# A change to a kernel

A Trainium2 kernel in Tile. Each change is traced through the code before it is run; then its result is given, and at the end why.

## The inputs

From the reference program:

~~~python
D_MODEL = 1024
BATCH = 1
SEQ = 1024
DEPTH = 1
CHUNK = 64
EPS = 1e-6
SSD_WIDTH = D_MODEL
SSD_HEAD_DIM = 64
SSD_HEADS = SSD_WIDTH // SSD_HEAD_DIM
SSD_GROUPS = 2
SSD_STATE = 128
SSD_CONV = 4
SSD_XBC = SSD_WIDTH + 2 * SSD_GROUPS * SSD_STATE
SC_WIDTH = D_MODEL
SC_GROUPS = 16
SC_CONV = 3
MIX_WIDTH = SSD_WIDTH + SC_WIDTH
IN_SIZES = (SSD_WIDTH, SSD_XBC, SSD_HEADS, SC_WIDTH, SC_WIDTH, SC_WIDTH)
IN_COLS = SSD_WIDTH + SSD_XBC + SSD_HEADS + 3 * SC_WIDTH
FFN_HIDDEN = 2816
FFN_CONV = 3
DT_MIN = 0.001
DT_MAX = 0.1
kernel_name = "hybrid_ssd_shortconv_adaln_block"
_first_inputs = setup_inputs
_narrow_inputs = setup_inputs
~~~

The reference program's inputs, by name, type and shape:

~~~text
x: float32 [1, 1024, 1024]
c: float32 [1, 1024]
w_ada: float32 [1, 1024, 6144]
b_ada: float32 [1, 6144]
norm1_w: float32 [1, 1024]
w_in: float32 [1, 1024, 5648]
ssd_conv_w: float32 [1, 4, 1536]
ssd_conv_b: float32 [1, 1536]
dt_bias: float32 [1, 16]
a_log: float32 [1, 16]
d_skip: float32 [1, 16]
ssd_norm_w: float32 [1, 1024]
sc_conv_w: float32 [1, 3, 1024]
sc_norm_w: float32 [1, 1024]
w_out: float32 [1, 2048, 1024]
norm2_w: float32 [1, 1024]
w_up: float32 [1, 1024, 5632]
ffn_conv_w: float32 [1, 3, 5632]
ffn_conv_b: float32 [1, 5632]
w_down: float32 [1, 2816, 1024]
final_norm_w: float32 [1024]
~~~

## The kernel

This version passes the check below. Parts that the changes do not touch are left out, as marked.

~~~python
from contextlib import ExitStack
import numpy as np
import concourse.bass as bass
import concourse.tile as tile
from concourse import mybir
from concourse._compat import with_exitstack
F32 = mybir.dt.float32
F32R = mybir.dt.float32r
I32 = mybir.dt.int32
AF = mybir.ActivationFunctionType
ALU = mybir.AluOpType
P = 128
T = 1024
D = 1024
ND = D // P
NT = T // P
NH = 16
HD = 64
NF = 22
EPS = 1e-6
CH = NT * NH
V_N1, V_CW, V_CB, V_SW, V_SN, V_YN, V_N2 = 0, 8, 56, 68, 92, 100, 108
V_FW, V_FB, V_C, V_BA = 116, 248, 292, 300
NV = 348
C_ID, C_CC, C_IN, C_SU, C_ON, C_SEL, C_SI = 0, 128, 256, 384, 512, 640, 672
NC = 688
@with_exitstack
def block_kernel(ctx: ExitStack, tc: tile.TileContext, x, crow, w_adat, w_m, w_z, w_dt,
                 w_out, w_up, w_down, vecs, rows, fnw, consts, out):
    nc = tc.nc
    PSUM = bass.MemoryType.PSUM
    left, right = "left", "right"
    pc = ctx.enter_context(tc.tile_pool(name="pc", bufs=1, side=left))
    ph = tc.alloc_tile_pool(name="ph", bufs=32, side=left)
    pw = tc.alloc_tile_pool(name="pw", bufs=4, side=left)
    pt = tc.alloc_tile_pool(name="pt", bufs=4, side=left)
    psm = ctx.enter_context(tc.tile_pool(name="psm", bufs=2, side=right))
    pd = ctx.enter_context(tc.tile_pool(name="pd", bufs=1, space=bass.MemoryType.DRAM))
    pg = ctx.enter_context(tc.tile_pool(name="pg", bufs=2, space=PSUM))
    ps = ctx.enter_context(tc.tile_pool(name="ps", bufs=4, space=PSUM))
    uid = [0]
    def nm(s):
        uid[0] += 1
        return f"{s}{uid[0]}"
    def big():
        return pg.tile([P, T], F32, tag="pg", name=nm("pg"))
    def bank():
        return ps.tile([P, 512], F32, tag="ps", name=nm("ps"))
    def hhalf(dt=F32R):
        return ph.tile([P, 512], dt, tag="H", name=nm("H"))
    def hpage():
        return hhalf(), hhalf()
    def small(dt=F32):
        return psm.tile([P, 512], dt, tag="sm", name=nm("sm"))
    def tpage(dt=F32):
        return pt.tile([P, T], dt, tag="T", name=nm("T"))
    def halves(page):
        return page[:, 0:512], page[:, 512:]
    def rawpage():
        return pw.tile([P, 1024], F32, tag="raw", bufs=3, name=nm("raw"))
    vec = pc.tile([P, NV], F32, name="vec")
    cst = pc.tile([P, NC], F32, name="cst")
    rw = pc.tile([P, 3, NH], F32, name="rw")
    ident = cst[:, C_ID:C_ID + P]
    ones = cst[:, C_ON:C_ON + P]
    def col(i):
        return vec[:, i:i + 1]
    def rsqrt(src, n, inv, space=None):
        def t_():
            return space.pop() if space else pc.tile([P, n], F32, tag=f"rs{n}", bufs=8,
                                                     name=nm("rs"))
# ... lines 72 to 86 left out
        return y
    def split(hi, lo, src, scale=None, eng=None):
        if scale is None:
            nc.scalar.activation(hi, src, AF.Copy)
            (eng or nc.vector).tensor_tensor(lo, src, hi.bitcast(F32), op=ALU.subtract)
        else:
            nc.scalar.activation(hi, src, AF.Copy, scale=scale)
            nc.vector.scalar_tensor_tensor(lo, src, scale, hi.bitcast(F32), op0=ALU.mult,
                                           op1=ALU.subtract)
    def mm3(o, ah, al, bh, bl, start, stop):
        nc.tensor.matmul(o, ah, bh, start=start, stop=False)
        nc.tensor.matmul(o, ah, bl, start=False, stop=False)
        nc.tensor.matmul(o, al, bh, start=False, stop=stop)
    def gemm_ct(w, hT, lT):
        o = big()
        wh = w[0].rearrange("p (k c) -> p k c", c=P)
        wl = w[1].rearrange("p (k c) -> p k c", c=P)
        for hf in range(2):
            s = slice(hf * 512, hf * 512 + 512)
            for k in range(ND):
                mm3(o[:, s], wh[:, k, :], wl[:, k, :], hT[k][hf], lT[k][hf],
                    k == 0, k == ND - 1)
        return o
    def load_w(src, fold=None, pool=None):
        raw = rawpage()
        nc.sync.dma_start(raw, src)
        if fold is not None:
            r2 = raw.rearrange("p (k c) -> p k c", c=512)
            nc.vector.tensor_tensor(r2, r2, fold.unsqueeze(1).to_broadcast([P, 2, 512]),
                                    op=ALU.mult)
        pool = pool or pw
        h = pool.tile([P, 1024], F32R, tag="wh", bufs=None if pool is pw else 2, name=nm("wh"))
        l = pool.tile([P, 1024], F32R, tag="wl", bufs=None if pool is pw else 2, name=nm("wl"))
        split(h, l, raw)
        return h, l
    def crow_in(t):
        nc.sync.dma_start(t, crow.partition_broadcast(P))
        nc.scalar.activation(t, t, AF.Silu)
        return t
    def mod_tile(name):
        return pc.tile([P, ND], F32, name=name)
    def mod_sum(t, sec, k, cr, raw=None):
        raw = rawpage() if raw is None else raw
        nc.sync.dma_start(raw, w_adat[sec * ND + k])
        nc.vector.scalar_tensor_tensor(raw, raw, 1.0, cr, op0=ALU.mult, op1=ALU.mult,
                                       accum_out=t[:, k:k + 1])
    def mod_shift(t, k, n, sec):
        b = V_BA + sec * ND + k
        nc.vector.tensor_tensor(t[:, k:k + n], t[:, k:k + n], vec[:, b:b + n], op=ALU.add)
    def mod_scale(t, k, n, sec, nv):
        mod_shift(t, k, n, sec)
        nc.vector.scalar_tensor_tensor(t[:, k:k + n], t[:, k:k + n], 1.0,
                                       vec[:, nv + k:nv + k + n], op0=ALU.add, op1=ALU.mult)
    def gate_out(t, sec):
        mod_shift(t, 0, ND, sec)
        o = bank()
        nc.tensor.transpose(o[:ND, 0:P], t, ident)
        gt = pc.tile([ND, P], F32, tag="gt", name=nm("gt"))
        nc.scalar.activation(gt, o[:ND, 0:P], AF.Copy)
        gd = pd.tile([D], F32, name=nm("gd"))
        nc.sync.dma_start(gd.rearrange("(k p) -> k p", p=P), gt)
        return gd
    px = tc.alloc_tile_pool(name="px", bufs=1, side=right)
    X = px.tile([P, NT, D], F32, name="X")
    a1 = tc.alloc_tile_pool(name="a1", bufs=1, side=left)
    ssq = pc.tile([P, NT], F32, name="ssq")
    A1c, sh1 = mod_tile("A1c"), mod_tile("sh1")
    b1p = mod_tile("b1p")
    def bcpage():
        return a1.tile([P, T], F32, tag="BC", bufs=4, name=nm("bc"))
    def mod1(k):
        mod_sum(A1c, 1, k, cr, bcpage())
        nc.vector.tensor_scalar(A1c[:, k:k + 1], A1c[:, k:k + 1], b1p[:, k:k + 1], col(V_N1 + k),
                                op0=ALU.add, op1=ALU.mult)
        mod_sum(sh1, 0, k, cr, bcpage())
        nc.gpsimd.tensor_tensor(sh1[:, k:k + 1], sh1[:, k:k + 1], col(V_BA + k), op=ALU.add)
    def xload(q):
        for c in range(q * 4, q * 4 + 4):
            nc.sync.dma_start(X[:, c, :], x[c * P:(c + 1) * P, :])
    def xnorm(q):
        for c in range(q * 4, q * 4 + 4):
            junk = a1.tile([P, D], F32, tag="seg", bufs=2, name=nm("junk"))
# ... lines 169 to 174 left out
        for i in range(4):
            c = q * 4 + i
            if i % 2:
                nc.scalar.activation(X[:, c, :], X[:, c, :], AF.Copy, scale=r[:, i:i + 1])
            else:
                nc.vector.tensor_scalar(X[:, c, :], X[:, c, :], r[:, i:i + 1], None, op0=ALU.mult)
# ... lines 181 to 183 left out
    nc.sync.dma_start(vec, vecs)
    nc.gpsimd.tensor_scalar(b1p, vec[:, V_BA + ND:V_BA + 2 * ND], 1.0, None, op0=ALU.add)
    xnorm(0)
    mod1(0)
# ... lines 188 to 195 left out
    def gpart(j, k, q):
        s = slice(q * 512, q * 512 + 512)
        ks = slice(k * P, (k + 1) * P)
        mm3(g8[j][:, s], w8[j][0][:, ks], w8[j][1][:, ks], hT[k][q], lT[k][q],
            k == 0, k == ND - 1)
    for k in range(ND):
# ... lines 202 to 204 left out
        for q in range(2):
            s = slice(q * 512, q * 512 + 512)
            o = bank()
            for i in range(4):
                nc.tensor.transpose(o[:, i * P:(i + 1) * P],
# ... lines 210 to 214 left out
        if k == 0:
# ... lines 216 to 218 left out
            wdr = a1.tile([P, ND, NH], F32, tag="cb", bufs=2, name="wdr")
# ... lines 220 to 222 left out
    for k in range(ND):
        for q in range(2):
            gpart(1, k, q)
    odt = [bank(), bank()]
    for k in range(ND):
        for q in range(2):
# ... lines 229 to 233 left out
    px = tc.alloc_tile_pool(name="px2", bufs=4, side=right, reuse_waits="tile")
    def xquarter(dt=F32):
        return px.tile([P, 4, 512], dt, tag="xq", name=nm("xq"))
    xq = [[xquarter(), xquarter()] for g in range(2)]
    def xv(c, g):
        return xq[g][c // 4][:, c % 4, :]
    dts = a1.tile([2 * NH, T], F32, tag="seg", bufs=2, name="dts")
    for hf in range(2):
        nc.vector.tensor_copy(dts[:, hf * 512:hf * 512 + 512], odt[hf][:2 * NH, :])
    o = bank()
    for c in range(NT):
        nc.tensor.matmul(o[:, c * NH:(c + 1) * NH], dts[:, c * P:(c + 1) * P],
                         cst[:2 * NH, C_SI:C_SI + NH], start=True, stop=True)
    def sm(name):
        return pc.tile([P, CH], F32, name=name)
    def hb(a):
        return a.unsqueeze(1).to_broadcast([P, NT, NH])
    def v3(a):
        return a.rearrange("p (c h) -> p c h", h=NH)
    dt, ccv, Ein, Dec, Cd = sm("dt"), sm("ccv"), sm("Ein"), sm("Dec"), sm("Cd")
    aneg = pc.tile([P, NH], F32, name="aneg")
# ... lines 255 to 272 left out
    nc.vector.tensor_tensor(v3(ac), v3(dt), hb(aneg), op=ALU.mult)
    o = bank()
    for i, cc in enumerate((C_CC, C_IN, C_SU, C_ON)):
        nc.tensor.matmul(o[:, i * P:(i + 1) * P], cst[:, cc:cc + P], ac, start=True, stop=True)
    nc.vector.tensor_copy(ccv, o[:, 0:P])
    ncv = sm("ncv")
    nc.vector.tensor_scalar(ncv, o[:, 0:P], -1.0, None, op0=ALU.mult)
    for i, d in ((1, Ein), (2, Dec), (3, Cd)):
        nc.scalar.activation(d, o[:, i * P:(i + 1) * P], AF.Exp)
    o = bank()
    nc.tensor.transpose(o[:, 0:P], ccv, ident)
    nc.scalar.activation(ccT, o[:, 0:P], AF.Copy)
    ccd = pd.tile([CH * P], F32, name="ccd")
    nc.sync.dma_start(ccd.rearrange("(p t) -> p t", t=P), ccT)
    B = [None, None]
    Cm = [None, None]
    def to_time(t, j):
        for q in range(2):
            o = bank()
            for i in range(4):
                c = q * 4 + i
                nc.tensor.transpose(o[:, i * P:(i + 1) * P], t[:, c * P:(c + 1) * P], ident)
            nc.scalar.activation(xq[j // 4][q][:, :, j % 4 * P:(j % 4 + 1) * P],
                                 o.rearrange("p (c d) -> p c d", d=P), AF.Copy)
    late = []
    def flush():
        while late:
            late.pop(0)()
# ... lines 301 to 317 left out
    NQ = NF // 2
    tdn = [[pd.tile([P, T], F32, name=f"tdn{i}{q}") for q in range(2)] for i in range(NQ)]
    def sub(o, i0, i1, eng=None):
        (eng or nc.vector).tensor_tensor(o, i0, i1, op=ALU.subtract)
    def combine(i, src, dst, pages):
        pages0 = pages
        if i % 2 == 0 or pages:
            pages = pages or [a1.tile([P, T], F32, tag="seg", bufs=2, name=nm("cmb")) for q in range(2)]
            (a, c), (b, d) = [halves(t) for t in pages]
            io = [(t, slice(0, T), q) for q, t in enumerate(pages)]
        else:
            a, b, c = [a1.tile([P, 512], F32, tag="st", bufs=3, name=nm("cmb")) for q in range(3)]
            d = a1.tile([P, 512], F32, tag="xd", bufs=1, name=nm("cmb"))
            io = [(t, slice(h * 512, h * 512 + 512), q) for t, h, q in
                  ((a, 0, 0), (b, 0, 1), (d, 1, 1), (c, 1, 0))]
        for t, s, q in io:
            nc.sync.dma_start(t, src[q][:, s])
        eng = nc.gpsimd if pages0 else None
        sub(a, b, a, eng)
        sub(b, d, b)
        sub(d, d, a, eng)
        sub(c, c, d)
        for t, s, q in io:
            nc.sync.dma_start(dst[q][:, s], t)
    tout = [[pd.tile([P, T], F32, name=f"tout{i}{q}") for q in range(2)] for i in range(8)]
    cmb = list(range(NQ + 8))
    tmv = [[pd.tile([P, T], F32, name=f"tmv{k}{q}") for q in range(2)] for k in range(4)]
    def whole(o, k, q):
        nc.vector.tensor_tensor(o, hT[k][q].bitcast(F32), lT[k][q].bitcast(F32), op=ALU.add)
    def combine_h(k):
        a, b = halves(tpage())
        c, d = small(), small()
        whole(a, k, 1)
# ... lines 351 to 359 left out
    def combine_w(i, pages=None):
        w, t = (w_out, tout[i]) if i < 8 else (w_down, tdn[i - 8])
        m = i if i < 8 else i - 8
        combine(i, [w[0, m], w[1, m]], t, pages)
    g1, g2 = mod_tile("g1"), mod_tile("g2")
    NCMB = (1, 1, 2, 1, 2, 1, 2, 1, 2, 1)
# ... lines 366 to 374 left out
    def ssd(c, g):
# ... lines 376 to 378 left out
        seg = a1.tile([P, 8, P], F32, tag="seg", bufs=2, name=nm("seg"))
        nc.sync.dma_start(seg.rearrange("p h t -> p (h t)"),
                          ccd[i0 * P:(i0 + 8) * P].partition_broadcast(P))
        nc.vector.tensor_tensor(seg, seg, ccv[:, i0:i0 + 8].unsqueeze(2).to_broadcast([P, 8, P]),
                                op=ALU.min)
        for h in range(8):
            nc.scalar.activation(seg[:, h, :], seg[:, h, :], AF.Exp,
                                 bias=ncv[:, i0 + h:i0 + h + 1])
        o = bank()
        nc.tensor.matmul(o[:, 0:P], B[g][:, cs], Cm[g][:, cs], start=True, stop=True)
        nc.tensor.transpose(o[:, P:2 * P], B[g][:, cs], ident)
        cb = a1.tile([P, P], F32, tag="cb", bufs=2, name=nm("cb"))
        nc.vector.tensor_tensor(cb, o[:, 0:P], cst[:, C_IN:C_IN + P], op=ALU.mult)
        bt = a1.tile([P, P], F32, tag="bt", bufs=2, name=nm("bt"))
        nc.scalar.activation(bt, o[:, P:2 * P], AF.Copy)
        nc.vector.tensor_tensor(seg, seg, cb.unsqueeze(1).to_broadcast([P, 8, P]),
                                op=ALU.mult)
        def hv(a):
            return a.rearrange("p (h d) -> p h d", d=HD)
        def hc(a):
            return a[:, i0:i0 + 8].unsqueeze(2).to_broadcast([P, 8, HD])
        xd = a1.tile([P, 512], F32, tag="xd", bufs=1, name=nm("xd"))
        nc.vector.tensor_tensor(hv(xd), hv(xg), hc(dt), op=ALU.mult)
        y = bank()
        for h in range(8):
            nc.tensor.matmul(y[:, h * HD:(h + 1) * HD], seg[:, h, :],
                             xd[:, h * HD:(h + 1) * HD], start=True, stop=True)
        nc.gpsimd.tensor_tensor(hv(xg), hv(xg),
                                rw[:, 2, g * 8:g * 8 + 8].unsqueeze(2).to_broadcast(
                                    [P, 8, HD]), op=ALU.mult)
        nc.vector.tensor_tensor(xg, y, xg, op=ALU.add)
        if c > 0:
            yo = bank()
            nc.tensor.matmul(yo, Cm[g][:, cs], state[g], start=True, stop=True)
            tp = small()
            nc.vector.tensor_tensor(hv(tp), hv(yo), hc(Ein), op=ALU.mult)
            nc.vector.tensor_tensor(xg, xg, tp, op=ALU.add)
        if c < NT - 1:
            dx = small()
            nc.gpsimd.tensor_tensor(hv(dx), hv(xd), hc(Dec), op=ALU.mult)
            so = bank()
            nc.tensor.matmul(so, bt, dx, start=True, stop=True)
            ns = a1.tile([P, 512], F32, tag="st", bufs=3, name=nm("st"))
            if c == 0:
                nc.scalar.activation(ns, so, AF.Copy)
            else:
                nc.gpsimd.tensor_tensor(hv(ns), hv(state[g]), hc(Cd), op=ALU.mult)
                nc.vector.tensor_tensor(ns, so, ns, op=ALU.add)
            state[g] = ns
    flush()
    npage = [0]
    cur = [None]
    pv = [None]
    wts = {}
    def w_half():
        if cur[0] is None:
            n = npage[0]
            npage[0] += 1
            pool, nb = (pv[0], 1) if pv[0] and n % 5 == 4 else (pw, None)
            h, l = [pool.tile([P, 1024], F32R, tag=t, bufs=nb, name=nm(t)) for t in ("wh", "wl")]
            cur[0] = (h[:, 512:], l[:, 512:])
            return h[:, 0:512], l[:, 0:512]
        r, cur[0] = cur[0], None
        return r
    def prep(p, srcs, s3_tile, two, sums, early=None):
        rg, rv = rawpage(), rawpage()
        W = wts[p] = {}
        nc.sync.dma_start(rg, srcs[0])
        nc.sync.dma_start(rv, srcs[1])
        a11, a12 = halves(rg)
        a21, a22 = halves(rv)
        s3 = []
        def sp(name, src, eng=early):
            def f():
                W[name] = w_half()
                split(W[name][0], W[name][1], src if src is not None else s3[0], eng=eng)
            return f
        def sub3():
            s3.append(s3_tile())
            sums.tensor_tensor(s3[0], a11, a21, op=ALU.subtract)
        def tt(o, i0, i1, op):
            return lambda: sums.tensor_tensor(o, i0, i1, op=op)
        first = [sp("A11", a11, None)] + ([sp("A12", a12, None)] if two else [])
        rest = [sub3, tt(a21, a21, a22, ALU.add), tt(a11, a21, a11, ALU.subtract),
                sp("S2", a11), sp("S1", a21), sp("S3", None)]
        if not two:
            rest.append(sp("A12", a12))
        rest += [sp("A22", a22), tt(a12, a12, a11, ALU.subtract), sp("S4", a12)]
        if p == ("s", 0):
            rest[5:] = rest[7:] + rest[5:7]
        return first + rest
    spairs = []
    for j in range(0, 8, 2):
        spairs += [(20 + j, 28 + j), (21 + j, 29 + j), (12 + j, 13 + j)]
    NS = len(spairs)
    def prep_s(p):
        return prep(("s", p), [w_m[i] for i in spairs[p]],
                    lambda: psc[0].tile([P, 512], F32, tag="t3", bufs=1, name=nm("s3")), p < 2,
                    nc.gpsimd if p > 3 else nc.vector)
    psc = [None]
    grow = pc.tile([P, D], F32, name="grow")
    yss = pc.tile([P, 2 * NT], F32, name="yss")
    A2c, sh2 = mod_tile("A2c"), mod_tile("sh2")
    ysd = [pd.tile([P, T], F32, name=f"ysd{j}") for j in range(8)]
    OPS = {n: [None] * 4 for n in ("B11", "B21", "T1", "T2", "T3", "T4", "B22")}
    def load_grow(gd):
        nc.sync.dma_start(grow, gd.partition_broadcast(P))
    def ssd_norm(g):
        r = rsqrt(yss[:, g * NT:(g + 1) * NT], NT, 1.0 / 512)
        for c in range(NT):
            nc.vector.tensor_scalar(xv(c, g), xv(c, g), r[:, c:c + 1], None, op0=ALU.mult)
    def ssd_tile(j, t):
        g, js = j // 4, slice(j % 4 * P, (j % 4 + 1) * P)
        for q in range(2):
            o = bank()
            for i in range(4):
                nc.tensor.transpose(o[:, i * P:(i + 1) * P], xv(q * 4 + i, g)[:, js], ident)
            nc.scalar.activation(t[:, q * 512:q * 512 + 512], o, AF.Copy, scale=col(V_YN + j))
        nc.sync.dma_start(ysd[j], t)
    def pair_ops(k, raw, h, l):
        nc.sync.dma_start(raw, tmv[k][0])
        split(h, l, raw)
        for i, n in enumerate(("T2", "T1")):
            OPS[n][k] = h[:, i * 512:i * 512 + 512], l[:, i * 512:i * 512 + 512]
    def quarter_pages():
        t = xquarter(F32R).rearrange("p a b -> p (a b)")
        return t[:, 0:T], t[:, T:]
    for g in range(2):
        wz = [load_w(w_z[g, i]) for i in range(4)]
        for tg in range(4):
            for i in range(2):
                ssd(tg * 2 + i, g)
            os_ = halves(big())
            for k in range(ND):
                wh = wz[k // 2][0][:, (k % 2) * 512:(k % 2) * 512 + 512]
# ... lines 514 to 525 left out
            if g == 1:
                if tg == 0:
                    ssd_norm(0)
                if tg in (1, 2):
                    for j in (2 * tg - 2, 2 * tg - 1):
                        ssd_tile(j, rawpage())
            if cmb and tg < 3:
                combine_w(cmb.pop(0), [rawpage(), rawpage()])
            if g == 0 and tg < 2:
                pair_ops(3 * tg, rawpage(), tpage(F32R), tpage(F32R))
            if g == 1 and tg == 2:
                pair_ops(1, rawpage(), *quarter_pages())
                pair_ops(2, rawpage(), *quarter_pages())
                w0 = prep_s(0)
    a1.release()
    psc[0] = tc.alloc_tile_pool(name="psc", bufs=1, side=left, reuse_waits="tile")
    def sc_page(tag, bufs):
        return psc[0].tile([P, T], F32, tag=tag, bufs=bufs, name=nm(tag))
    def add(o, i0, i1):
        nc.vector.tensor_tensor(o, i0, i1, op=ALU.add)
    def prod(o, wname, bname, p, start, stop, ks=range(4)):
        w, b_ = wts[p][wname], OPS[bname]
        for k in ks:
            s = slice(k * P, (k + 1) * P)
            mm3(o, w[0][:, s], w[1][:, s], b_[k][0], b_[k][1], start and k == 0,
                stop and k == 3)
    def prod_to(wname, bname, p):
        o = bank()
        prod(o, wname, bname, p, True, True)
        return o
    nxt = []
    def take(n):
        for _ in range(min(n, len(nxt))):
            nxt.pop(0)()
    for k in range(4):
        OPS["B11"][k] = hT[k][0], lT[k][0]
        OPS["B21"][k] = hT[k + 4][0], lT[k + 4][0]
        OPS["B22"][k] = hT[k + 4][1], lT[k + 4][1]
    std = pd.tile([16, T], F32, name="std")
    rd = pd.tile([16, T], F32, name="rd")
    sel = pc.tile([P, 32], F32R, name="sel")
    nc.vector.tensor_copy(sel, cst[:, C_SEL:C_SEL + 32])
    yd = [pd.tile([P, T], F32, name=f"yd{j}") for j in range(8)]
    def stats(j, q, tile):
        s = slice(q * 512, q * 512 + 512)
        t = []
        def squares():
            sq = psc[0].tile([P, 512], F32, tag="sq", bufs=3, name=nm("sq"))
            nc.scalar.activation(sq, acs[j][:, s], AF.Square)
            t.extend([sq, tile(F32R), tile(F32R)])
            split(t[1], t[2], sq)
        def sums():
            o = bank()
            nc.tensor.matmul(o[:32, :], sel, t[1], start=True, stop=False)
            nc.tensor.matmul(o[:32, :], sel, t[2], start=False, stop=True)
            d = t[0] if tile is small else tile(F32)
            nc.scalar.activation(d[:2, :], o[:2, :], AF.Copy)
            nc.scalar.dma_start(std[2 * j:2 * j + 2, s], d[:2, :])
        return squares, sums
    stq = []
    def stat():
        if stq and stq[0][0] is None:
            stq.pop(0)[1]()
        if stq:
            f = stq[0]
            f[0]()
            stq[0] = (None, f[1])
    def sc_stats(j0, j1, pg_):
        n = (j1 - j0) * 16
        st, *space = [pg_[:n, i * P:(i + 1) * P] for i in range(4)]
        nc.sync.dma_start(st, std[2 * j0:2 * j1].rearrange("g (c t) -> (g c) t", t=P))
        r = rsqrt(st, P, 1.0 / 64, space)
        nc.sync.dma_start(rd[2 * j0:2 * j1].rearrange("g (c t) -> (g c) t", t=P), r)
    def uts(tag):
        return psc[0].tile([P, 512], F32, tag=tag, bufs=1, name=nm(tag))
    acs = {}
    def pair_s(p, g, v):
        if p % 3 < 2:
# ... lines 604 to 606 left out
            ac = acs[j] = sc_page("ac", 3)
            nc.scalar.activation(ac, v, AF.Copy, scale=w[2])
            for i in (1, 2):
                nc.vector.scalar_tensor_tensor(ac[:, i:], v[:, :T - i], w[2 - i], ac[:, i:],
                                               op0=ALU.mult, op1=ALU.add)
            return
        for i, f in enumerate((g, v)):
            j = p // 3 * 2 + i
            nc.vector.tensor_tensor(acs[j], f, acs[j], op=ALU.mult)
            nc.sync.dma_start(yd[j], acs[j])
            stq.extend([stats(j, q, small if p < NS - 1 else hhalf) for q in range(2)])
    for tag, n, w in (("ac", 3, T), ("v", 1, T), ("u", 1, 512), ("t3", 1, 512), ("u2", 1, 512),
                      ("u3", 1, 512)):
        psc[0].tile([P, w], F32, tag=tag, bufs=n, name=nm("r"))
    k0, k1 = ("s", 0), ("s", 1)
    with tc.high_priority(offset=100):
        for f in w0:
            f()
        p1 = prod_to("A11", "B11", k0)
        u = uts("u")
        nc.scalar.activation(u, p1, AF.Copy)
        p2 = prod_to("A12", "B21", k0)
        gs = big()
        add(gs[:, 0:512], p2, u)
        p6 = prod_to("S2", "T2", k0)
        u2, u3 = uts("u2"), uts("u3")
# ... lines 633 to 637 left out
        raw = sc_page("ac", 3)
# ... lines 639 to 651 left out
    add(gs[:, 512:], p3, u3)
    nxt = prep_s(1)
    take(2)
    p1 = prod_to("A11", "B11", k1)
    u = uts("u")
    nc.scalar.activation(u, p1, AF.Copy)
    p2 = prod_to("A12", "B21", k1)
    gs1 = big()
    add(gs1[:, 0:512], p2, u)
    for j, t in enumerate(tpages):
        ssd_tile(4 + j, t)
    take(4)
    for k, raw in ((0, traw[2]), (1, traw[3])):
# ... lines 665 to 679 left out
    def mod_half(t, sec, k):
        if k == 0:
            hs[0] = pc.tile([P, 2, ND], F32, tag="hs", bufs=2, name=nm("hs"))
        for q in range(2):
            s, w = slice(q * 512, q * 512 + 512), small()
            nc.sync.dma_start(w, w_adat[sec * ND + k][:, s])
            nc.vector.scalar_tensor_tensor(w, w, 1.0, cr[:, s], op0=ALU.mult, op1=ALU.mult,
                                           accum_out=hs[0][:, q, k:k + 1])
        if k == ND - 1:
            add(t, hs[0][:, 0, :], hs[0][:, 1, :])
    for p in range(1, NS):
        k0 = ("s", p)
        nxt = prep_s(p + 1) if p + 1 < NS else []
        g_, v_ = gs, v
        gs = big() if p > 1 else gs1
        if p > 1:
            p1 = prod_to("A11", "B11", k0)
        pair_s(p - 1, g_, v_)
        if p > 1:
            u = uts("u")
            nc.scalar.activation(u, p1, AF.Copy)
        if p > 1:
            p6 = prod_to("S2", "T2", k0)
# ... lines 703 to 718 left out
        if p > 1:
            p2 = prod_to("A12", "B21", k0)
            add(gs[:, 0:512], p2, u)
        stat()
        take(2)
# ... lines 724 to 736 left out
        if p == NS - 2:
            sc_stats(0, 6, rawpage())
    pair_s(NS - 1, gs, v)
    mod_scale(A2c, 0, ND, 4, V_N2)
    mod_shift(sh2, 0, ND, 3)
    Y = [None] * 16
    pys = [None]
    def yhalf(dt=F32):
        return pys[0].tile([P, 512], dt, tag="ys", name=nm("ys"))
    for j in range(8):
        Y[j] = [hhalf(F32), hhalf(F32)]
    def ssd_load(q):
        for j in range(8):
            nc.sync.dma_start(Y[j][q], ysd[j][:, q * 512:q * 512 + 512])
# ... lines 751 to 754 left out
    pys[0] = tc.alloc_tile_pool(name="pys", bufs=16, side=left, reuse_waits="tile")
    for j in range(8):
        Y[8 + j] = [yhalf(), yhalf()]
    def sc_pair(i, q):
        rt, s = halves(tpage()), slice(q * 512, q * 512 + 512)
        for h in range(2):
            j = 2 * i + h
            y = Y[8 + j][q]
            nc.sync.dma_start(y, yd[j][:, s])
            for g in range(2):
                nc.sync.dma_start(rt[h][g * 64:(g + 1) * 64, :],
                                  rd[2 * j + g, s].partition_broadcast(64))
            nc.vector.scalar_tensor_tensor(y, y, col(V_SN + j), rt[h], op0=ALU.mult, op1=ALU.mult)
    def sw_operands(Y, load, eng=None):
        def m1(i):
            return Y(i)[0], load(i, 0, 0), []
        def m2(i):
            gl, gr, vl, vr = Y(i)
            return vl, load(i, 0, 1), [lambda: sub(gl, gl, gr, eng), lambda: add(gr, gr, vr)]
        def m5(i):
            gl, gr, vl, vr = Y(i)
            return gr, load(i, 2, 0), [lambda: sub(gr, vr, gl)]
        def m6(i):
            gl, gr, vl, vr = Y(i)
            return gr, load(i, 3, 1), [lambda: sub(vl, vl, gr, eng)]
        def m3(i):
            return Y(i)[2], load(i, 1, 1), []
        def m7(i):
            return Y(i)[0], load(i, 3, 0), []
        def m4(i):
            return Y(i)[3], load(i, 2, 1), []
        return m1, m2, m5, m6, m3, m7, m4
    def acc_banks():
        return list(halves(big())) + [bank(), bank()]
    def operand(f, i, ring, eng=None):
        h, l = ring()
        a, w, after = f(i)
        split(h[:, 0:512], l[:, 0:512], a)
        split(h[:, 512:], l[:, 512:], w, eng=eng)
        for g in after:
            g()
        return h[:, 0:512], l[:, 0:512], h[:, 512:], l[:, 512:]
    def dmm(o, c, op, start, stop):
        ah, al, bh, bl = op
        cs = slice(c * P, (c + 1) * P)
        mm3(o, ah[:, cs], al[:, cs], bh, bl, start, stop)
    later = []
    def defer(n):
        for _ in range(min(n, len(later))):
            later.pop(0)()
    def product(f, n, ring, o=None, i0=0, i1=None, pops=1, eng=None):
        o = o or acc_banks()
        for i in range(i0, n if i1 is None else i1):
            op = operand(f, i, ring, eng)
            for c in range(4):
                dmm(o[c], c, op, i == 0, i == n - 1)
            defer(pops)
        return o
    nring = [0]
    wq = [None]
    def ring_o():
        n = nring[0]
        nring[0] += 1
        if n % 3 == 0:
            return tpage(F32R), tpage(F32R)
        return [pw.tile([P, T], F32R, tag=t, name=nm(t)) for t in ("wh", "wl")]
    NM2 = 3
    quarters = [(i, 0, 0) for i in range(7)] + [(i, 0, 1) for i in range(NM2)] + [(7, 0, 0)]
    quarters += [(i, 0, 1) for i in range(NM2, 8)]
    for page, half in ((2, 0), (3, 1), (1, 1), (3, 0), (2, 1)):
        quarters += [(i, page, half) for i in range(8)]
    ahead = []
    def fetch():
        if not quarters:
            return
        i, page, half = quarters.pop(0)
        if wq[0] is None:
            t, wq[0] = halves(rawpage())
        else:
            t, wq[0] = wq[0], None
        src = w_out[page, i] if page < 2 else tout[i][page - 2]
        nc.sync.dma_start(t, src[:, half * 512:half * 512 + 512])
        ahead.append(t)
    def load_o(i, page, half):
        fetch()
        return ahead.pop(0)
    def Yo(i):
        return Y[2 * i] + Y[2 * i + 1]
    m1, m2, m5, m6, m3, m7, m4 = sw_operands(Yo, load_o)
    def gate(t, c, hf):
        s = slice(hf * 512, hf * 512 + 512)
        nc.vector.tensor_tensor(t, t, grow[:, s], op=ALU.mult)
        add(xa[c][:, s], xa[c][:, s], t)
    def hset():
        return [hhalf(F32) for c in range(4)]
    for j, f in enumerate(stq):
        later += [f[1]] + [lambda j=j: sc_pair(j, 0)] * (j < 3)
    for _ in range(4):
        fetch()
    later += [lambda: ssd_load(1), lambda: sc_stats(6, 8, pgs)]
    pgs = hhalf(F32)
    o = product(m1, 8, ring_o, i1=7, pops=2, eng=nc.gpsimd)
    later += [lambda: sc_pair(3, 0)] + [lambda i=i: sc_pair(i, 1) for i in range(4)]
    o2 = product(m2, 8, ring_o, i1=NM2, eng=nc.gpsimd)
    op = operand(m1, 7, ring_o)
    for c in range(4):
        dmm(o[c], c, op, False, True)
    px.release()
    pxa = tc.alloc_tile_pool(name="pxa", bufs=1, side=right, reuse_waits="tile")
    xa = [pxa.tile([P, D], F32, name=f"xa{c}") for c in range(NT)]
    later += [lambda c=c: nc.sync.dma_start(xa[c], x[c * P:(c + 1) * P, :]) for c in range(NT)]
    acc = hset()
    for c in range(4):
        nc.scalar.activation(acc[c], o[c], AF.Copy)
    o = product(m2, 8, ring_o, o2, NM2, eng=nc.gpsimd)
    c11 = hset()
    for c in range(4):
        add(c11[c], o[c], acc[c])
    later += [lambda: None] * 2 + [lambda c=c: gate(c11[c], c, 0) for c in range(4)]
    o = product(m5, 8, ring_o)
    u4 = hset()
    for c in range(4):
        nc.scalar.activation(u4[c], o[c], AF.Copy)
    o = product(m6, 8, ring_o)
    for c in range(4):
        add(acc[c], o[c], acc[c])
        add(u4[c], u4[c], acc[c])
    o = product(m3, 8, ring_o)
    c12 = hset()
    for c in range(4):
        add(c12[c], o[c], u4[c])
    x2d = [pd.tile([P, D], F32, name=f"x2d{c}") for c in range(NT)]
    def x_norm(c):
        nc.sync.dma_start(x2d[c], xa[c])
        sq = pc.tile([P, 2], F32, tag="sq1", bufs=4, name=nm("sq1"))
        junk = small()
        for hf in range(2):
            nc.scalar.activation(junk, xa[c][:, hf * 512:hf * 512 + 512], AF.Square,
                                 accum_out=sq[:, hf:hf + 1])
        nc.vector.tensor_tensor(sq[:, 0:1], sq[:, 0:1], sq[:, 1:2], op=ALU.add)
        r = rsqrt(sq[:, 0:1], 1, 1.0 / D)
        xn[c] = xa[0] if c == NT - 1 else xa[c]
        if c < NT - 1:
            nc.scalar.activation(xn[c], xa[c], AF.Copy, scale=r)
        else:
            nc.scalar.activation(xn[c][:, 0:512], xa[c][:, 0:512], AF.Copy, scale=r)
            nc.vector.tensor_scalar(xn[c][:, 512:], xa[c][:, 512:], r, None, op0=ALU.mult)
    def f_tile(q, k):
        o = bank()
        for i in range(4):
            nc.tensor.transpose(o[:, i * P:(i + 1) * P], xn[4 * q + i][:, k * P:(k + 1) * P], ident)
        f = yhalf()
        nc.scalar.activation(f, o, AF.Identity, scale=A2c[:, k:k + 1], bias=sh2[:, k:k + 1])
        return f
    xn = [None] * NT
    f0, f1 = [None] * ND, [None] * ND
    def half0(k):
        f0[k] = f_tile(0, k)
        o = OPS["B11" if k < 4 else "B21"]
        o[k % 4] = hpage()
        split(o[k % 4][0], o[k % 4][1], f0[k])
    for c in range(4):
        later += [lambda c=c: gate(c12[c], c, 1), lambda c=c: x_norm(c)]
    o = product(m7, 8, ring_o)
    for c in range(4):
        add(acc[c], o[c], acc[c])
        add(u4[c], o[c], u4[c])
    later += [lambda k=k: half0(k) for k in range(8)]
    for c in range(4):
        later += [lambda c=c: gate(u4[c], c + 4, 1), lambda c=c: gate(acc[c], c + 4, 0)]
    NL = 4
    o4 = product(m4, 8, ring_o, i1=8 - NL, pops=3)
    ops = [operand(m4, i, ring_o) for i in range(8 - NL, 8)]
    defer(len(later))
    npage[0] = 0
    def prep_u(p):
        def s3_tile():
            if p == 0:
                return s3_first
            return pv[0].tile([P, 512], F32, tag="t3", bufs=1, name=nm("s3"))
        return prep(p, [w_up[2 * p], w_up[2 * p + 1]], s3_tile, p < 2,
                    nc.gpsimd if p > 1 else nc.vector, nc.gpsimd if p == 0 else None)
    w0 = prep_u(0)
    u_first, s3_first = halves(rawpage())
    for f in w0[:5]:
        f()
    w0 = w0[5:]
    for c in range(4):
        for i in range(NL):
            dmm(o4[c], c, ops[i], False, i == NL - 1)
        t = hhalf(F32)
        nc.vector.tensor_tensor(t, o4[c], grow[:, 0:512], op=ALU.mult)
        add(xa[c + 4][:, 0:512], xa[c + 4][:, 0:512], t)
        with tc.high_priority(offset=60):
            x_norm(c + 4)
    load_grow(gd2)
    nput = [0]
    def f1_tiles(k):
        f1[k] = f_tile(1, k)
        f1[k + 4] = f_tile(1, k + 4)
    def put(name, k, src, eng=None):
        n = nput[0]
        nput[0] += 1
        if n < 8:
            d = hpage()
        elif n < 12:
            d = halves(tpage(F32R))
        elif n == 15:
            d = small(F32R), small(F32R)
        else:
            d = yhalf(F32R), yhalf(F32R)
        OPS[name][k] = d
        split(d[0], d[1], src, eng=eng)
    for f in w0:
        f()
    p6, p5 = halves(big())
    G = {0: big()}
    p7 = G[0][:, 0:512]
    p1 = bank()
    prod(p1, "A11", "B11", 0, True, True)
    nc.scalar.activation(u_first, p1, AF.Copy)
    f1_tiles(0)
    f1_tiles(1)
    p2 = bank()
    prod(p2, "A12", "B21", 0, True, True)
    f1_tiles(2)
    f1_tiles(3)
    pxa.release()
    for k in range(4):
        t3 = small()
        with tc.high_priority(offset=60):
            sub(f0[k], f1[k], f0[k])
            sub(t3, f1[k + 4], f1[k])
            sub(f1[k], f1[k + 4], f0[k])
            put("T2", k, f1[k])
            put("T1", k, f0[k])
            put("T3", k, t3)
        prod(p6, "S2", "T2", 0, True, True, [k])
        prod(p5, "S1", "T1", 0, True, True, [k])
        prod(p7, "S3", "T3", 0, True, True, [k])
    for k in range(4):
        sub(f0[k + 4], f0[k + 4], f1[k], nc.gpsimd)
        put("T4", k, f0[k + 4], nc.gpsimd)
        put("B22", k, f1[k + 4], nc.gpsimd)
    pv[0] = tc.alloc_tile_pool(name="pv", bufs=1, side=right, reuse_waits="tile")
    hd = [pd.tile([P, T], F32, name=f"hd{p}") for p in range(NF - 1)]
    def utile(tag):
        return pv[0].tile([P, 512], F32, tag=tag, bufs=1, name=nm(tag))
    cv = {}
    def conv_in(g, j):
        t = pv[0].tile([P, T], F32, tag="cv", bufs=3, name=nm("cv"))
        nc.scalar.activation(t, g, AF.Identity, scale=col(V_FW + 88 + j), bias=col(V_FB + j))
        return t
    def conv_taps(t, g, j):
        for i in (1, 2):
            nc.vector.scalar_tensor_tensor(t[:, i:], g[:, :T - i], col(V_FW + (2 - i) * 44 + j),
                                           t[:, i:], op0=ALU.mult, op1=ALU.add)
    def gate_end(p):
        g = G[p]
        cv[p, 0] = conv_in(g, p)
        take(2)
        conv_taps(cv[p, 0], g, p)
        nc.scalar.activation(cv[p, 0], cv[p, 0], AF.Silu)
    def pair_end(p):
        last = p == NF - 1
        o = hp_tile(p) if last else cv[p, 1]
        nc.vector.tensor_tensor(o, cv[p, 0], cv[p, 1], op=ALU.mult)
        if not last:
            nc.sync.dma_start(hd[p], o)
    def prod1(p):
        p1 = bank()
        prod(p1, "A11", "B11", p, True, True)
        return p1
    def copy1(p1):
        u = utile("u")
        nc.scalar.activation(u, p1, AF.Copy)
        return u
    def prod2(p):
        p2 = bank()
        prod(p2, "A12", "B21", p, True, True)
        return p2
    early_ops = []
    def early_operand(i):
        def load():
            raw = rawpage()
            nc.sync.dma_start(raw[:, 0:512], hd[2 * i][:, 0:512])
            nc.sync.dma_start(raw[:, 512:], w_down[0, i, :, 0:512])
            early_ops.append([raw])
        def sp(j):
            def f():
                h, l = w_half()
                split(h, l, early_ops[i][0][:, j * 512:j * 512 + 512])
                early_ops[i] += [h, l]
            return f
        load()
        return [sp(0), sp(1)]
    u = u_first
    for p in range(NF):
        nxt = prep_u(p + 1) if p + 1 < NF else sum(map(early_operand, range(3)), [])
        if p:
            G[p] = big()
            if p > 1:
                p1 = prod1(p)
            gate_end(p - 1)
            if p > 1:
                u = copy1(p1)
            p6 = bank()
            prod(p6, "S2", "T2", p, True, True)
        u2, u3 = utile("u2"), utile("u3")
        add(u2, p6, u)
        take(3)
        if p:
            pair_end(p - 1)
            take(1)
            p5, p7 = bank(), bank()
            prod(p5, "S1", "T1", p, True, True)
            prod(p7, "S3", "T3", p, True, True)
        v = pv[0].tile([P, T], F32, tag="v", bufs=1, name=nm("v"))
        add(u3, p7, u2)
        add(v[:, 512:], p5, u3)
        add(u2, p5, u2)
        take(2)
        if p > 1:
            p2 = prod2(p)
        add(G[p][:, 0:512], p2, u)
        if p == 0:
            u, p2 = copy1(prod1(1)), prod2(1)
        p4 = bank()
        prod(p4, "A22", "T4", p, True, True)
        add(v[:, 0:512], p4, u3)
        cv[p, 1] = conv_in(v, NF + p)
        take(2)
        conv_taps(cv[p, 1], v, NF + p)
        p3 = bank()
        prod(p3, "S4", "B22", p, True, True)
        add(G[p][:, 512:], p3, u2)
        take(20)
    NE = len(early_ops)
    o = acc_banks()
    for i in range(NE):
        for c in range(4):
            dmm(o[c], c, early_ops[i][1:], i == 0, False)
    pys[0].release()
    pt.release()
    pw.release()
    ph.release()
    pl = ctx.enter_context(tc.tile_pool(name="pl", bufs=1, side=left, reuse_waits="tile"))
    def load_d(i, page, half):
        if first:
            return first.pop()
        t = pl.tile([P, 512], F32, tag="wr", bufs=6, name=nm("wr"))
        src = w_down[page, i] if page < 2 else tdn[i][page - 2]
        nc.sync.dma_start(t, src[:, half * 512:half * 512 + 512])
        return t
    def ring():
        return [pl.tile([P, T], F32R, tag="ring", bufs=12, name=nm("rg")) for i in range(2)]
    hp = {}
    def hp_tile(k):
        hp[k] = pl.tile([P, T], F32, name=f"hp{k}")
        return hp[k]
    def load_hid(k):
        if k < NF - 1:
            nc.sync.dma_start(hp_tile(k), hd[k])
    def L(k):
        return hp[k][:, 0:512]
    def R(k):
        return hp[k][:, 512:]
    first = []
    first.append(load_d(NE, 0, 0))
    acc = [pl.tile([P, 512], F32, name=f"acc{c}") for c in range(4)]
    def Yd(i):
        for k in (2 * i, 2 * i + 1):
            if k not in hp:
                load_hid(k)
        return L(2 * i), R(2 * i), L(2 * i + 1), R(2 * i + 1)
    m1, m2, m5, m6, m3, m7, m4 = sw_operands(Yd, load_d)
    def m1(i):
        load_hid(2 * i)
        return L(2 * i), load_d(i, 0, 0), []
    def gate_t4(i):
        def f():
            t = R(2 * i)
            nc.sync.dma_start(t, tdn[i][0][:, 512:])
            nc.vector.tensor_tensor(t, t, grow[:, 0:512], op=ALU.mult)
        return f
    def m4(i):
        return R(2 * i + 1), R(2 * i), []
    later += [lambda: None] * 4 + [lambda: gate_end(NF - 1), lambda: pair_end(NF - 1)]
    o = product(m1, NQ, ring, o, NE)
    for c in range(4):
        nc.scalar.activation(acc[c], o[c], AF.Copy)
    pv[0].release()
    pr_ = ctx.enter_context(tc.tile_pool(name="pr", bufs=1, side=right, reuse_waits="tile"))
    o = product(m2, NQ, ring)
    def xtile(c, hf):
        t = pr_.tile([P, 512], F32, tag="xt", bufs=2, name=nm("xt"))
        nc.sync.dma_start(t, x2d[c][:, hf * 512:hf * 512 + 512])
        return t
    sq = pc.tile([P, 2, NT], F32, name="sqf")
    def gated(t, c, hf):
        xt = xtile(c, hf)
        nc.vector.tensor_tensor(t, t, grow[:, hf * 512:hf * 512 + 512], op=ALU.mult)
        nc.vector.tensor_tensor(t, t, xt, op=ALU.add)
    def squared(t, c, hf, junk=None):
        junk = small() if junk is None else junk
        nc.scalar.activation(junk, t, AF.Square, accum_out=sq[:, hf, c:c + 1])
        nc.vector.tensor_tensor(t, t, fw[:, hf * 512:hf * 512 + 512], op=ALU.mult)
    res = {}
    def finish(n0, n1):
        n = n1 - n0
        r = pc.tile([P, n], F32, tag=f"rf{n}", bufs=2, name=nm("rf"))
        nc.vector.tensor_tensor(r, sq[:, 0, n0:n1], sq[:, 1, n0:n1], op=ALU.add)
        r = rsqrt(r, n, 1.0 / D)
        for i in range(n):
            c = n0 + i
            ri = r[:, i:i + 1]
            lt, rt = res[c, 0], res[c, 1]
            nc.scalar.activation(lt, lt, AF.Copy, scale=ri)
            nc.sync.dma_start(out[c * P:(c + 1) * P, 0:512], lt)
            if c >= 4:
                nc.vector.tensor_scalar(rt, rt, ri, None, op0=ALU.mult)
            else:
                nc.scalar.activation(rt, rt, AF.Copy, scale=ri)
            nc.sync.dma_start(out[c * P:(c + 1) * P, 512:], rt)
    fw = pr_.tile([P, D], F32, name="fw")
    nc.sync.dma_start(fw, fnw.partition_broadcast(P))
    for c in range(4):
        res[c, 0] = pr_.tile([P, 512], F32, name=f"y{c}")
        add(res[c, 0], o[c], acc[c])
    def rest(c):
        def f():
            xt, t = xtile(c + 4, 0), acc[c]
            nc.vector.tensor_tensor(t, t, grow[:, 0:512], op=ALU.mult)
            add(t, t, xt)
        return f
    def done(c, hf):
        def f():
            gated(res[c, hf], c, hf)
            squared(res[c, hf], c, hf)
        return f
    def fin(n0, n1):
        return lambda: finish(n0, n1)
    later += [lambda: None] * 3 + [done(c, 0) for c in range(4)]
    o = product(m5, NQ, ring)
    u4 = [pr_.tile([P, 512], F32, name=f"u4{c}") for c in range(4)]
    for c in range(4):
        nc.scalar.activation(u4[c], o[c], AF.Copy)
    o = product(m6, NQ, ring)
    for c in range(4):
        add(acc[c], o[c], acc[c])
        add(u4[c], u4[c], acc[c])
    later += [gate_t4(i) for i in range(NQ)]
    o = product(m3, NQ, ring)
    for c in range(4):
        t = res[c, 1] = pr_.tile([P, 512], F32, name=f"z{c}")
        add(t, o[c], u4[c])
    later += [done(0, 1), done(1, 1), fin(0, 2), done(2, 1), done(3, 1), fin(2, 4)]
    o = product(m7, NQ, ring)
    for c in range(4):
        add(acc[c], o[c], acc[c])
# ... lines 1215 to 1217 left out
    NL = 5
    o = product(m4, NQ, ring, i1=NQ - NL)
    ops = [operand(m4, i, ring) for i in range(NQ - NL, NQ)]
    defer(len(later))
# ... lines 1222 to 1245 left out
def _cols(a):
    return np.ascontiguousarray(a.reshape(-1, P).T)
def _stationary(w):
    k, n = w.shape
    return np.ascontiguousarray(
        w.reshape(k // P, P, n // P, P).transpose(2, 1, 0, 3).reshape(n // P, P, k))
def _moving(w):
    k, n = w.shape
    return np.ascontiguousarray(
        w.reshape(k // 256, 2, P, 2, 512).transpose(3, 0, 2, 1, 4).reshape(2, k // 256, P, 1024))
def kernel(**inputs):
# ... lines 1257 to 1262 left out
    NFH = w_up.shape[1] // 2
    up = _stationary(w_up)
    arrays = {
# ... lines 1266 to 1271 left out
        "w_out": _moving(a["w_out"][0]),
        "w_up": np.stack([up[:NF], up[NF:]], axis=1).reshape(2 * NF, P, 1024),
        "w_down": _moving(a["w_down"][0]),
        "vecs": np.concatenate(
# ... lines 1276 to 1284 left out
    args = {
        k: nc.dram_tensor("in_" + k, v.shape, mybir.dt.from_np(v.dtype), kind="ExternalInput").ap()
        for k, v in arrays.items()
    }
    out = nc.dram_tensor("out_0", (T, D), F32, kind="ExternalOutput").ap()
# ... lines 1290 to 1294 left out
~~~

## The check

Each version is built for the chip and then run in the instruction-level simulator with its race detector on. The run must end, and the outputs must be finite and agree with the reference within bounds. A version can fail by a data race, a semaphore race, a deadlock, NaN or inf, wrong values, a read of memory that it has not written, or a refusal by the build. The simulator fills memory that was never written with NaN and refuses most reads of bytes that still belong to an earlier tile. Tile gives a tile its slot at its first write; tiles of one tag take their slots in the order in which the code first writes them, while other ready work may be reordered; a deadlock over slots is found when the kernel is built.

## Change 1, to the kernel above

~~~diff
--- before.py
+++ after.py
@@ -434,7 +434,7 @@
         if cur[0] is None:
             n = npage[0]
             npage[0] += 1
-            pool, nb = (pv[0], 1) if pv[0] and n % 5 == 4 else (pw, None)
+            pool, nb = (pv[0], 1) if pv[0] and n % 5 == 0 else (pw, None)
             h, l = [pool.tile([P, 1024], F32R, tag=t, bufs=nb, name=nm(t)) for t in ("wh", "wl")]
             cur[0] = (h[:, 512:], l[:, 512:])
             return h[:, 0:512], l[:, 0:512]
@@ -815,7 +815,7 @@
     def ring_o():
         n = nring[0]
         nring[0] += 1
-        if n % 3 == 0:
+        if n == 0 or n > 15 and n % 3 == 0:
             return tpage(F32R), tpage(F32R)
         return [pw.tile([P, T], F32R, tag=t, name=nm(t)) for t in ("wh", "wl")]
     NM2 = 3
@@ -871,7 +871,7 @@
     for c in range(4):
         add(c11[c], o[c], acc[c])
     later += [lambda: None] * 2 + [lambda c=c: gate(c11[c], c, 0) for c in range(4)]
-    o = product(m5, 8, ring_o)
+    o = product(m5, 8, ring_o, eng=nc.gpsimd)
     u4 = hset()
     for c in range(4):
         nc.scalar.activation(u4[c], o[c], AF.Copy)
@@ -935,7 +935,7 @@
         return prep(p, [w_up[2 * p], w_up[2 * p + 1]], s3_tile, p < 2,
                     nc.gpsimd if p > 1 else nc.vector, nc.gpsimd if p == 0 else None)
     w0 = prep_u(0)
-    u_first, s3_first = halves(rawpage())
+    u_first, s3_first, u_next = [hhalf(F32) for i in range(3)]
     for f in w0[:5]:
         f()
     w0 = w0[5:]
@@ -967,6 +967,9 @@
         split(d[0], d[1], src, eng=eng)
     for f in w0:
         f()
+    w1 = prep_u(1)
+    for f in w1[:2]:
+        f()
     p6, p5 = halves(big())
     G = {0: big()}
     p7 = G[0][:, 0:512]
@@ -977,6 +980,11 @@
     f1_tiles(1)
     p2 = bank()
     prod(p2, "A12", "B21", 0, True, True)
+    p1 = bank()
+    prod(p1, "A11", "B11", 1, True, True)
+    nc.scalar.activation(u_next, p1, AF.Copy)
+    p2n = bank()
+    prod(p2n, "A12", "B21", 1, True, True)
     f1_tiles(2)
     f1_tiles(3)
     pxa.release()
@@ -1050,7 +1058,7 @@
         return [sp(0), sp(1)]
     u = u_first
     for p in range(NF):
-        nxt = prep_u(p + 1) if p + 1 < NF else sum(map(early_operand, range(3)), [])
+        nxt = w1[2:] if p == 0 else prep_u(p + 1) if p + 1 < NF else sum(map(early_operand, range(3)), [])
         if p:
             G[p] = big()
             if p > 1:
@@ -1078,7 +1086,7 @@
             p2 = prod2(p)
         add(G[p][:, 0:512], p2, u)
         if p == 0:
-            u, p2 = copy1(prod1(1)), prod2(1)
+            u, p2 = u_next, p2n
         p4 = bank()
         prod(p4, "A22", "T4", p, True, True)
         add(v[:, 0:512], p4, u3)
~~~

### Trace

1. The hunks, in order.
 - `w_half`: the page taken from `pv[0]` moves from `n % 5 == 4` to `n % 5 == 0`. Tags `wh`/`wl`, 4 slots in `pw`, 1 in `pv`.
 - `ring_o`: `tpage` is taken at n == 0 and, above 15, at multiples of 3. Otherwise `wh`/`wl` of `pw`.
 - `product(m5, ...)`: gains `eng=nc.gpsimd`, which affects the `lo` subtraction of the weight split.
 - `u_first, s3_first, u_next`: now three `hhalf(F32)` tiles (tag `H`, 32 slots of [128, 512]) instead of two halves of a `raw` page.
 - `w1 = prep_u(1)` with its first two closures run early: two `raw` pages and two weight halves.
 - Products A11·B11 and A12·B21 of p = 1 moved before `f1_tiles(2)`; `u_next` and bank `p2n` are new.
 - The loop uses `w1[2:]` as `nxt` at p = 0, and `u, p2 = u_next, p2n`.

2. `w_half`. For p = 0 and p = 1 `two` is true, so each takes 7 halves: A11, A12, S2, S1, S3, A22, S4. Halves 0 to 6 are p = 0 on pages 0 to 3. A11 of p = 1 is half 7 (second half of page 3) and A12 is half 8 (first half of page 4). At that moment `pv[0]` is None, so page 4 comes from `pw`, as its fifth page. Does it wait for ever? Page 0 holds A11 and A12 of p = 0, whose only readers are the products `p1` and `p2`; those need only B11, B21 and free banks. Page 0 is then released. Page 5 (n % 5 == 0) is requested inside `take`, when `pv[0]` exists. The next `pv` page is 10, several pairs later. No cycle is seen here.

3. `ring_o`. `return [pw.tile(...) for t in ("wh", "wl")]` now serves n = 1 to 15. Each ring pair is read by the `dmm` calls of one operand and is then free, so four slots rotate. The operands kept across other work are few: `ops` near the end holds NL = 4, n = 52 to 55 over 56 operands. With n = 54 on `tpage`, three are in `pw`, within 4. That range is not altered by the edit.

4. m5 on GpSimd. The operand call is `split(h[:, 512:], l[:, 512:], w, eng=eng)`. `w` is a half of a `raw` page, and `h`, `l` are SBUF pages. The Trainium skill's PSUM page says GpSimd cannot touch PSUM; no operand here is in PSUM. The scale is None, so the `eng` branch is reached. Legal.

5. `raw` pages. `rg` and `rv` of p = 0 are read in place until S4. All remaining `w0` closures are issued before `prep_u(1)`, so the 3 slots recycle once those splits run. `s3_first` no longer takes a `raw` page. It is written by `sub3` (third closure, in `w0[:5]`) and last read by the S3 split. It is written before it is read.

6. The names of p = 1. `u_next` is written by `nc.scalar.activation(u_next, p1, AF.Copy)`, and `p2n` by the product from A12 and B21. Both read weight halves written by `w1[:2]`. At p = 0, `add(G[p][:, 0:512], p2, u)` still uses `u_first` and the first `p2`, since the swap comes after it. `nxt = w1[2:]` continues with `sub3`. Its `s3_tile` takes `pv[0]`, because p is 1. The values line up.

7. PSUM. `ps` has 4 banks. `p2` and `p2n` stay live through the puts, and the second `p1` is freed by the copy. That leaves two for `f1_tiles(2)` and `f1_tiles(3)`, each of whose banks is freed by its activation. `p6, p5 = halves(big())` and `G[0]` fill both `pg` slots. The inner products before the loop body's `p4` use only those pages. Banks suffice up to there.

8. Tag `H`: how many tiles must live together? `half0(k)` for k = 0 to 7 does `o[k % 4] = hpage()`, that is 16 tiles for B11 and B21. They are read by `prod(p1, "A11", "B11", p, ...)` and `prod(p2, "A12", "B21", p, ...)` up to p = 21, so they never free here. `put` has `if n < 8: d = hpage()`, another 16 tiles: n = 0, 1, 2 (T2, T1, T3 of k = 0), 3 to 5 (k = 1), 6 and 7 (T2 and T1 of k = 2). They too are read until p = 21. That is 16 + 16 = 32 = `bufs=32`, exactly full.

9. The added tiles. `s3_first` frees after its split, and the four `t` tiles free after their adds. `u_first` is written before the puts and read in the loop at p = 0. `u_next` is written before the puts too and is read at p = 1 by `add(G[p][:, 0:512], p2, u)`. With both live, 16 + 2 = 18 slots are taken and 14 remain: n = 0 to 6 fit, while n = 7 (T1 of k = 2) finds none for its `hi` and `lo`.

10. Can `u_first` free early? Its readers are `add(u2, p6, u)` and the add into `G[0][:, 0:512]`. `p6` needs T2[0..3]; T2[2] is n = 6 (fits) and T2[3] is n = 9, on `tpage`. `p7` needs T3[2] and T3[3], n = 8 and 11, also on `tpage`. If the scheduler moves these past the stalled put, `u_first` can be freed. That gives one slot. T1[2] needs two.

11. Can `u_next` free? Its reader writes `G[1]`, a tile of tag `pg` with 2 slots, held by the `p6`/`p5` page and by `G[0]`.
 - The first page frees only after `add(v[:, 512:], p5, u3)` and `add(u2, p5, u2)`, and `p5` is `prod(p5, "S1", "T1", 0, True, True, [k])` over k = 0 to 3, which reads T1[2].
 - `G[0]` frees only after `gate_end(0)`, which reads `G[0][:, 512:]`, written from `p3` and `u2`. That `u2` includes `p5`.
 
 Both pages therefore wait for T1[2].

12. The ring closes: T1[2] `lo` waits for an `H` slot, that slot waits for `u_next`'s read, the read waits for a `pg` slot, the slot waits for `p5`, and `p5` waits for T1[2]. Would writing `u_next` after the puts help? The order of first writes within a tag is the code's, so it precedes them. Even placed last it would be a 33rd tile against 32 permanent ones. In the earlier form `u_first` lay in a `raw` page and `copy1(prod1(1))` used `utile("u")`, so `H` held only the 32.

13. Partly omitted bodies (`rsqrt`, `pair_s`, `xnorm`) cannot alter this: the 32 long-lived tiles and both extra ones come from printed lines.

14. Weighing. Steps 2 to 7 close without a fault. Steps 8 to 12 give a slot cycle independent of schedule, met when slots are assigned, before any simulated value. The forecast is a deadlock found at build.

Verdict before the run: it deadlocks (chance of passing: 4 in 100).

### Result

The version deadlocked.

~~~text
DeadlockException: Deadlock detected!
Tile pg1307_7190 (needed by I-7264, InstTensorTensor from kernel.py::545) is waiting for a slot of tag 'pg' of pool 'pg' (bufs=2); all of that tag's slots are held by pg1232_6858, pg1233_6859.
Tile H1271_7029 (needed by I-7031, InstActivation from kernel.py::90) is waiting for a slot of tag 'H' of pool 'ph' (bufs=32); all of that tag's slots are held by H1142_6494, H1143_6495, H1146_6505, H1147_6506, H1150_6516, H1151_6517, H1156_6546, H1157_6547, H1160_6557, H1161_6558, H1164_6568, H1165_6569, H1171_6599, H1172_6600, H1175_6610, H1176_6611, H1189_6677, H1191_6679, H1255_6975, H1256_6976, H1257_6979, H1258_6980, H1259_6983, H1260_6984, H1262_7000, H1263_7001, H1264_7004, H1265_7005, H1266_7008, H1267_7009, H1269_7025, H1270_7026.
Tile ps1312_7202 (needed by I-7203, InstMatmult from kernel.py::97) is waiting for a slot of tag 'ps' of pool 'ps' (bufs=4); all of that tag's slots are held by ps1243_6902, ps1245_6929, ps1300_7145, ps1304_7169.
Tile raw1328_7305 (needed by I-7307, InstDMACopy from kernel.py::447) is waiting for a slot of tag 'raw' of pool 'pw' (bufs=3); all of that tag's slots are held by raw1305_7186, raw1306_7187, raw1327_7304.
Tile wh1315_7224 (needed by I-7258, InstActivation from kernel.py::90) is waiting for a slot of tag 'wh' of pool 'pw' (bufs=4); all of that tag's slots are held by wh1222_6831, wh1230_6854, wh1302_7163, wh1309_7193.
Tile wh1325_7300 (needed by I-7324, InstActivation from kernel.py::90) is waiting for a slot of tag 'wh' of pool 'pv' (bufs=1); all of that tag's slots are held by wh1298_7140.
If the tiles on a line above must be live at the same time, raise bufs= for their tag or give some of them another tag.
  line 1298, in kernel: with _tile.TileContext(nc) as tc:
~~~

## Trying a fix

Steps 8 to 12 found it: H1271_7029 is T1[2]'s `lo`; H1255_6975 took the slot of its `hi`, so one is missing. `u_next` holds it, waiting on pg1307_7190. Both temporaries must leave `H`; a `raw` page can carry them, `u_next` reusing the dead `s3_first` half.

~~~diff
--- before.py
+++ after.py
@@ -936,5 +936,6 @@
                     nc.gpsimd if p > 1 else nc.vector, nc.gpsimd if p == 0 else None)
     w0 = prep_u(0)
-    u_first, s3_first, u_next = [hhalf(F32) for i in range(3)]
+    u_first, s3_first = halves(rawpage())
+    u_next = s3_first
     for f in w0[:5]:
         f()
~~~

`H` returns to its 32 lasting tiles. The S3 split of p = 0 is issued before the copy into `u_next`, so that half is dead by then. The new risk is `raw`: this page now stays until p = 1, leaving two for `prep_u(2)`. Those come from `w1`, whose splits need only weight pages that p = 0 frees, and page 5 from `pv`. A later fault in the new `wh` rotation remains possible but looks unlikely. Chance of passing: 84 in 100.

The patched version passed the check.

The patched version passed, though not on a chip. It cures the fault and keeps the early products of p = 1. It gives up a `raw` page until p = 1, and the copy into `u_next` waits for the S3 split. "`H1255_6975` took the slot of its `hi`" is false: H1255 is T2[0]'s `hi`, and H1271 is T1[2]'s `hi`. "one is missing" is false: both slots are. Moving `u_next` alone was not tested.

## Why change 1 failed

Tiles of one tag are first written in code order, by the stated rule. By the code's counts, a temporary written before operands that fill its tag and stay to the end must be freed without needing an operand that has no slot yet. The held list bears the count out: 16 tiles of B11 and B21, `u_first` (H1189), `u_next` (H1191) and the 14 tiles of the first seven puts make 32.

On a chip. The build stops while the instructions are being ordered, so no program exists and nothing reaches a chip.

The trace in hindsight. The verdict was right. Steps 8, 9 and 11 decided it.

Step 12 is false in "T1[2] `lo` waits for an `H` slot": H1271 is the `hi`, which `split` writes with the activation that the message names. `u_first` (H1189) was still held, so the one-slot release that step 10 treated as possible had not happened.

Step 2 is false in "The next `pv` page is 10, several pairs later". Each pair takes 7 halves, so half 20, first on page 10, is S4 of p = 2, the very next pair. The message shows it as wh1325 waiting in `pv`.

Step 11 is incomplete in "Its reader writes `G[1]`": `add(u2, p6, u)` at p = 1 also reads `u_next`. The add into `G[1]` is the last reader, so the ring stands.

The held list settles that `s3_first` (H1190) frees. The changes of steps 3 and 4 stay as they were in the patched version.

To carry over. When a change moves temporaries into a tag whose slots a later loop fills with operands kept to the end, count permanent plus live temporary tiles at each first write. Then check whether a reader of the temporary waits, directly or through the slots of another tag, on an operand that the count leaves without a slot.
